# Token shift, gated recurrence, routed experts and two layer norms

A Trainium2 kernel in Tile, and a series of changes to it. Each change is traced through the code, then its result is given.

phase_project multiplies the tokens by w_in as three F32R products per tile and writes the results to DRAM. phase_rwkv then walks 32 units, each being 256 tokens of one of two groups of three head pairs, and every unit has four chunks of 64 tokens. The generators load, prep, merge, chunk, post and others are cut into pieces whose places are sorted to give the code order, and Tile derives slots and semaphores from it. In chunk, h picks one of the two banks of PA (pza and pzu) and of PR (pzr), and the chunk's parity picks the half of the partitions. phase_out, phase_moe and phase_final follow with the output product, routing, experts and the last norm.

## The inputs

The reference program's inputs, by name, type and shape:

~~~text
x: float32 [1, 4096, 1024]
w_in: float32 [1, 1024, 2816]
pool_w: float32 [1, 4, 64, 64]
pool_scale: float32 [1, 256]
mu_shift: float32 [1, 2560]
w0: float32 [1, 768]
w_up: float32 [1, 64, 768]
a0: float32 [1, 768]
a_up: float32 [1, 64, 768]
g_up: float32 [1, 128, 768]
k_k: float32 [1, 768]
k_a: float32 [1, 768]
r_k: float32 [1, 12, 64]
lnx_g: float32 [1, 768]
lnx_b: float32 [1, 768]
w_out: float32 [1, 1024, 1024]
ln1_g: float32 [1, 1024]
ln1_b: float32 [1, 1024]
router_group: float32 [1, 1024, 4]
router_group_b: float32 [1, 4]
router_expert: float32 [1, 1024, 32]
router_expert_b: float32 [1, 32]
exp_gate: float32 [1, 32, 1024, 256]
exp_up: float32 [1, 32, 1024, 256]
exp_down: float32 [1, 32, 256, 1024]
ln2_g: float32 [1, 1024]
ln2_b: float32 [1, 1024]
~~~

## The kernel

This version passes the check below. Parts that the changes do not touch are left out, as marked.

~~~python
import math
from contextlib import ExitStack
import concourse.bass as bass
from concourse import mybir
F32 = mybir.dt.float32
F32R = mybir.dt.float32r
I32 = mybir.dt.int32
AF = mybir.ActivationFunctionType
OP = mybir.AluOpType
PSUM = bass.MemoryType.PSUM
D = 1024
S = 4096
KD = D // 128
NPAIR = 6
SEG = 512
CDEC = 0.5 * math.exp(-0.5)
ALPHA = 2.0 ** 0.25
def identity(nc, t, value=1.0):
    nc.gpsimd.memset(t, 0.0)
    nc.gpsimd.affine_select(out=t, in_=t, compare_op=OP.not_equal, fill=value, base=0,
                            pattern=[[-1, t.shape[1]]], channel_multiplier=1)
def phase_project(tc, A, rkv, lora, mixT):
# ... lines 23 to 26 left out
    NT = S // SEG
    QS = SEG // 128
    with ExitStack() as ctx:
        cst = ctx.enter_context(tc.tile_pool(name="pj_c", bufs=1))
        wst = ctx.enter_context(tc.tile_pool(name="pj_w", bufs=2))
        xp = ctx.enter_context(tc.tile_pool(name="pj_x", bufs=3))
        xtp = ctx.enter_context(tc.tile_pool(name="pj_xt", bufs=2))
        zp = ctx.enter_context(tc.tile_pool(name="pj_z", bufs=3))
        pacc = ctx.enter_context(tc.tile_pool(name="pj_acc", bufs=4, space=PSUM))
        ptr = ctx.enter_context(tc.tile_pool(name="pj_tr", bufs=3, space=PSUM))
        ident = cst.tile([128, 128], F32, name="pj_id")
        identity(nc, ident)
        muc = cst.tile([128, 20], F32, name="muc")
        nc.sync.dma_start(muc, mu.rearrange("l (c p) -> p (l c)", p=128))
        omu = cst.tile([128, 20], F32, name="omu")
        nc.vector.tensor_scalar(omu, muc, -1.0, 1.0, op0=OP.mult, op1=OP.add)
        carry = cst.tile([128, 20], F32, name="carry")
        nc.vector.memset(carry, 0.0)
        pw = cst.tile([128, 2, 128], F32, name="pw")
# ... lines 46 to 49 left out
        psc = cst.tile([128, 2], F32, name="psc")
        nc.sync.dma_start(psc, A["pool_scale"].rearrange("l (c p) -> p (l c)", p=128))
        invw = cst.tile([128, 2, SEG], F32, name="invw")
# ... lines 53 to 55 left out
        invw0 = cst.tile([128, 2, 16], F32, name="invw0")
# ... lines 57 to 60 left out
        H = 16
        pcar = cst.tile([128, 2, H], F32, name="pcar")
        nc.vector.memset(pcar, 0.0)
        def cols(g):
            c = [("l", 256 + 2304 + 128 * i, 18 + i) for i in range(2)] if g == 0 else \
                [("p", 128 * i, i) for i in range(2)]
            for j in range(3):
                c += [("z", 256 + 768 * j + 128 * p, 6 * j + p) for p in range(3 * g, 3 * g + 3)]
            return c
        wpool = ctx.enter_context(tc.tile_pool(name="pj_wr", bufs=1))
        for g in range(2):
# ... lines 72 to 74 left out
            def load_x(t):
                hi = xtp.tile([128, KD, SEG], F32R, name="xhi")
                lo = xtp.tile([128, KD, SEG], F32R, name="xlo")
                for q in range(QS):
                    xq = xp.tile([128, D], F32, name="xq")
                    nc.sync.dma_start(xq, x[t * SEG + q * 128:t * SEG + (q + 1) * 128, :])
                    qs = slice(q * 128, (q + 1) * 128)
                    for k0 in range(0, KD, 4):
                        pt = ptr.tile([128, 4, 128], F32, name="pt")
# ... lines 84 to 91 left out
            for i, (kind, c0, ix) in enumerate(ct):
                ws = wst.tile([128, KD, 128], F32, name="ws")
                nc.scalar.dma_start(ws, w_in[:, :, c0:c0 + 128])
                h = wpool.tile([128, KD, 128], F32R, name=f"wh{i}")
                l = wpool.tile([128, KD, 128], F32R, name=f"wl{i}")
# ... lines 97 to 100 left out
            for t in range(NT):
# ... lines 102 to 105 left out
                for i, (kind, c0, ix) in enumerate(ct):
                    if i in later:
                        later.pop(i)()
                    ps = pacc.tile([128, SEG], F32, name="acc")
                    for k in range(KD):
                        nc.tensor.matmul(ps, lhsT=whi[i][:, k, :], rhs=xhi[:, k, :], start=k == 0, stop=False)
                        nc.tensor.matmul(ps, lhsT=whi[i][:, k, :], rhs=xlo[:, k, :], start=False, stop=False)
                        nc.tensor.matmul(ps, lhsT=wlo[i][:, k, :], rhs=xhi[:, k, :], start=False, stop=k == KD - 1)
                    tok = slice(t * SEG, (t + 1) * SEG)
                    if kind == "p":
                        zb = zp.tile([128, H + SEG], F32, name="pzb", bufs=1)
# ... lines 117 to 119 left out
                        W = H + SEG
                        a = zp.tile([128, W], F32, name="pa", bufs=1)
                        b = zp.tile([128, W], F32, name="pb", bufs=1)
                        nc.vector.tensor_tensor(a[:, 1:], zb[:, 1:], zb[:, :W - 1], op=OP.add)
                        if ix == 0:
                            nc.vector.tensor_tensor(b[64:, 3:], a[64:, 3:], a[64:, 1:W - 2], op=OP.add)
                            nc.vector.tensor_copy(b[:64, 3:], a[:64, 3:])
                        else:
                            nc.vector.tensor_tensor(b[:, 3:], a[:, 3:], a[:, 1:W - 2], op=OP.add)
                            nc.vector.tensor_tensor(a[:, 7:], b[:, 7:], b[:, 3:W - 4], op=OP.add)
# ... lines 130 to 132 left out
                        if t == 0:
                            nc.vector.tensor_tensor(m[:, :16], m[:, :16], invw0[:, ix, :], op=OP.mult)
                            nc.vector.tensor_tensor(m[:, 16:], m[:, 16:], invw[:, ix, 16:], op=OP.mult)
                        else:
                            nc.vector.tensor_tensor(m, m, invw[:, ix, :], op=OP.mult)
                        nc.vector.tensor_tensor(m, m, zb[:, H:], op=OP.subtract)
                        def mix(ix=ix, m=m, tok=tok):
                            pp = pacc.tile([128, SEG], F32, name="acc")
                            nc.tensor.matmul(pp, lhsT=pw[:, ix, :], rhs=m, start=True, stop=True)
                            po = zp.tile([128, SEG], F32, name="po", bufs=1)
                            nc.scalar.activation(po, pp, AF.Copy, scale=psc[:, ix:ix + 1])
                            nc.sync.dma_start(mixT[ix * 128:(ix + 1) * 128, tok], po)
                        later[i + 3] = mix
                        continue
                    zm = zp.tile([128, SEG + 1], F32, name="zm")
# ... lines 148 to 150 left out
                    zo = zp.tile([128, SEG], F32, name="zo")
# ... lines 152 to 155 left out
                    if ix == 18:
                        nc.scalar.activation(zo[:64], zo[:64], AF.Tanh)
                    else:
                        nc.scalar.activation(zo, zo, AF.Tanh, scale=0.5)
                        nc.vector.tensor_scalar(zo, zo, 0.5, 0.5, op0=OP.mult, op1=OP.add)
                    zh = zp.tile([128, 2, SEG], F32R, name="zh", bufs=1)
# ... lines 162 to 164 left out
TT = 256
NC = TT // 64
NU = 2 * (S // TT)
CP = 3 * NC
ST = 24 * NC
LOAD = [-5, 92]
GATE = [-63]
PREP = [-76, -70, -67, -67, -62, -62, -55, -55, -48, -36, -31, -31, -30, -23, -17, -15, -15, -15, -13, -7, 3, 4, 7, 7, 7, 7, 8, 28, 30, 30]
BONUS = [7, 13, 19]
MERGE = [50, 82, 94, 94, 101, 101]
POST = [-2, -2, 11, 11, 20, 23, 35, 37, 49, 50, 57, 60, 62]
TAIL = [-1]
VALUES = [-43]
CHUNK = [0, 6, 12]
def phase_rwkv(tc, A, rkv, lora, mixT, gsc, dsc, rsc):
    nc = tc.nc
    with ExitStack() as ctx:
        cst = ctx.enter_context(tc.tile_pool(name="rw_c", bufs=1))
        ld = ctx.enter_context(tc.tile_pool(name="rw_l", bufs=2))
        un = ctx.enter_context(tc.tile_pool(name="rw_u", bufs=3))
        ptr = ctx.enter_context(tc.tile_pool(name="rw_pt", bufs=3, space=PSUM))
        pch = ctx.enter_context(tc.tile_pool(name="rw_pc", bufs=1, space=PSUM))
        units = {}
        lor = {}
        def load(n):
            t, g = divmod(n, 2)
            u = units[n] = {}
            tok = slice(t * TT, (t + 1) * TT)
            def get(j):
                x = u["rkv"[j]] = (un if j == 2 else ld).tile([128, 3, TT], F32, name="ld_" + "rkv"[j])
                nc.sync.dma_start(x, rkv[j][:, 3 * g:3 * g + 3, tok])
            get(0)
            get(1)
            if g == 0:
                lw = ld.tile([128, TT], F32R, name="lw")
                la = ld.tile([128, TT], F32R, name="la")
                for x, o in ((lw, 0), (la, 64)):
                    for i in range(2):
                        nc.sync.dma_start(x[64 * i:64 * i + 64].bitcast(F32), lora[0][o:o + 64, i, tok])
                lor[t] = [lw, la, None]
            yield
            get(2)
            yield
        lo, up = slice(0, 64), slice(64, 128)
        rc, ac = (lo, up), (up, lo)
        def split(name, src):
            n = src.shape[0]
            w = stg.tile([128, 768], F32, name=name)
            for o in range(0, 128, n):
                nc.scalar.dma_start(w[o:o + n], src)
            h = cst.tile([128, 768], F32R, name=name + "h")
            l = cst.tile([128, 768], F32R, name=name + "l")
            nc.scalar.activation(h, w, AF.Copy)
            nc.vector.tensor_tensor(l, w, h.bitcast(F32), op=OP.subtract)
            if n == 64:
                nc.vector.memset(l[64:].bitcast(F32), 0.0)
            return h, l
        brief = ctx.enter_context(ExitStack())
        stg = brief.enter_context(tc.tile_pool(name="rw_w", bufs=1))
# ... lines 224 to 226 left out
        ident = cst.tile([128, 128], F32, name="rw_id")
        identity(nc, ident)
        ones = cst.tile([128, 128], F32, name="ones")
        ones2 = cst.tile([128, 128], F32, name="ones2")
        cen = cst.tile([128, 128], F32, name="cen")
        avg = cst.tile([128, 128], F32, name="avg")
# ... lines 233 to 241 left out
        for j in range(2):
            mask = cst.tile([128, 128], F32, name=f"mask{j}")
# ... lines 244 to 249 left out
        smask = cst.tile([128, NC, 64], F32, name="smask")
        nc.vector.memset(smask, 1.0)
        nc.vector.memset(smask[:, :, 0:1], 0.0)
        eye = cst.tile([96, 16, 32], F32, name="eye")
        nc.gpsimd.memset(eye, 0.0)
        for f in (1, 0):
            e = eye if f else eye[:48]
            if f == 0:
                nc.gpsimd.memset(e, 0.0)
# ... lines 259 to 264 left out
        rows = stg.tile([len(vecs) * NPAIR, 128], F32, name="rows")
        for i, m in enumerate(vecs):
            ap = A[m] if len(A[m].shape) == 2 else A[m].rearrange("l h d -> l (h d)")
            nc.sync.dma_start(rows[i * NPAIR:(i + 1) * NPAIR], ap.rearrange("l (c p) -> (l c) p", p=128))
        ps = ptr.tile([128, len(vecs), NPAIR], F32, name="tr")
        nc.tensor.transpose(ps.rearrange("p a b -> p (a b)"), rows, ident[:len(vecs) * NPAIR, :len(vecs) * NPAIR])
        chans = cst.tile([128, len(vecs), NPAIR], F32, name="chans")
        nc.vector.tensor_copy(chans, ps)
        hw0, ha0, kkc, ka2, lg, lb, rkc = (chans[:, i, :] for i in range(len(vecs)))
        ka1 = cst.tile([128, NPAIR], F32, name="ka1")
# ... lines 275 to 277 left out
        P65 = cst.tile([128, CP, 65], F32, name="p65")
        nc.vector.memset(P65[:, :, 0:1], 1.0)
        def zeroed(name, shape, n):
            out = []
            for i in range(n):
                t = cst.tile(shape, F32, name=f"{name}{i}")
                (nc.gpsimd if len(out) % 2 else nc.vector).memset(t, 0.0)
                out.append(t)
            return out
        Us = zeroed("ut", [128, 2, CP // 2, 64], 2)
        RSs = [cst.tile([128, 2, 2, 3, 64], F32, name=f"rs{i}") for i in range(3)]
# ... lines 289 to 291 left out
        pr = ctx.enter_context(tc.tile_pool(name="rw_p", bufs=1))
        ch = ctx.enter_context(tc.tile_pool(name="rw_h", bufs=2))
        po = ctx.enter_context(tc.tile_pool(name="rw_o", bufs=1))
        def gate(t):
            lor[t][2] = ld.tile([128, 2, TT], F32R, name="lgt")
            nc.sync.dma_start(lor[t][2].bitcast(F32), lora[1][:, :, t * TT:(t + 1) * TT])
            yield
# ... lines 299 to 301 left out
        trio = lambda dt=F32: ptr.tile([128, 3, 128], dt, name="tr")
        duo = lambda: ptr.tile([128, 2, TT], F32, name="tr")
        def prep(n):
# ... lines 305 to 308 left out
            thw = pr.tile([128, 3, TT], F32, name="thw")
            tha = pr.tile([128, 3, TT], F32, name="tha")
            kx = pr.tile([128, 3, TT], F32, name="kx")
            sq = pr.tile([128, 3, TT], F32, name="sq")
# ... lines 313 to 333 left out
            rt = po.tile([128, 3, TT], F32, name="ysq")[:2]
            for p0, m in ((0, 2), (2, 1)):
                ps = duo()
                for p in range(m):
                    nc.tensor.matmul(ps[:, p, :], lhsT=ones2, rhs=sq[:, p0 + p, :], start=True, stop=True)
                nc.scalar.activation(rt[:, p0:p0 + m, :], ps[:2, :m, :], AF.Copy)
                yield
            nc.sync.dma_start(rsc[n], rt)
            yield
            rn = pr.tile([96, 32], F32, name="rn", bufs=2)
# ... lines 344 to 350 left out
            pc = u["pc"] = un.tile([128, CP], F32, name="pc", bufs=4)
# ... lines 352 to 360 left out
            AR = u["AR"] = un.tile([128, CP, 128], F32, name="ar")
# ... lines 362 to 371 left out
            KB = u["KB"] = un.tile([128, CP, 128], F32, name="kb")
# ... lines 373 to 381 left out
            G = u["G"] = un.tile([128, 2, CP, 128], F32, name="g")
            for c in range(NC):
                ps = [trio(), trio()]
                for p in range(3):
                    i = p * NC + c
                    for h, hs in enumerate((lo, up)):
                        nc.tensor.matmul(ps[h][:, p, :], lhsT=KB[hs, i, :], rhs=AR[hs, i, :], start=True, stop=True)
                for h in range(2):
                    nc.vector.tensor_tensor(G[:, h, c::NC, :], ps[h],
# ... lines 391 to 397 left out
        def bonus(n):
# ... lines 399 to 406 left out
            bv = u["bv"] = un.tile([128, 3, TT], F32, name="bv", bufs=4)
            for p0, m in ((0, 2), (2, 1)):
                ps = duo()
                for p in range(m):
                    nc.tensor.matmul(ps[:, p, :], lhsT=ones, rhs=k2[:, p0 + p, :], start=True, stop=True)
                nc.vector.tensor_tensor(bv[:, p0:p0 + m, :], ps[:, :m, :], v[:, p0:p0 + m, :], op=OP.mult)
                yield
        def invert(n, rn):
            e = nc.gpsimd
            G = pr.tile([96, 32, 32], F32, name="gi")
# ... lines 417 to 421 left out
            Dh = units[n]["D"] = pr.tile([96, 16, 32], F32, name="db", bufs=2)
            e.tensor_tensor(Dh, eye, rn.unsqueeze(1).to_broadcast([96, 16, 32]), op=OP.mult)
            e.tensor_tensor(G, G, rn.unsqueeze(1).to_broadcast([96, 32, 32]), op=OP.mult)
            tmp = pr.tile([96, 256], F32, name="tmp")
# ... lines 426 to 431 left out
        def merge(n):
            u = units[n]
            U = u["U"] = Us[n % 2]
# ... lines 435 to 444 left out
            W = ch.tile([128, CP, 32], F32, name="w", bufs=1)
            nc.vector.transpose(W[:96], Uf[:96, :, :32])
            yield
            G = u["G"].rearrange("p h (q j) t -> p j (h q) t", j=2)
            quarter = [(slice(a.start, a.start + 32), slice(a.start + 32, a.start + 64)) for a in ac]
            for s in range(2):
                ps = [ptr.tile([128, CP, 32], F32, name="tr") for _ in range(2)]
                for q in range(CP):
                    if q == CP // 2:
                        yield
                    for j in range(2):
                        q0, q1 = quarter[j]
                        if s == 0:
                            nc.tensor.matmul(ps[j][q1, q, :], lhsT=G[q0, j, q, q1], rhs=W[q0, q, :],
                                             start=True, stop=True)
                        else:
                            nc.tensor.matmul(ps[j][q0, q, :], lhsT=W[q1, q, :], rhs=Uf[q1, q, 32:],
                                             start=True, stop=True)
                for j in range(2):
                    q0, q1 = quarter[j]
                    if s == 0:
                        nc.scalar.activation(W[q1], ps[j][q1], AF.Copy)
                    else:
                        nc.vector.tensor_copy(Uf[q0, :, 32:], ps[j][q0])
                yield
        NM = NU * NC
        HP = [(h, p) for p in range(3) for h in range(2)]
        ops = {m: {} for m in range(NM + 2)}
        cur = [0, 0]
        PA = pch.tile([128, 2, 512], F32, name="pza")
        PR = pch.tile([128, 2, 512], F32, name="pzr")
        three = lambda x: x.rearrange("p h (a i) -> p h a i", i=64)
        pza, pzu, pzr = three(PA[:, :, :192]), three(PA[:, :, 192:384]), three(PR[:, :, :192])
        def tail(m):
            n, c = divmod(m, NC)
            u = units[n]
            T = ops[m]["T"] = ch.tile([128, 3, 128], F32, name="kbT")
            ps = trio()
            for p in range(3):
                nc.tensor.transpose(ps[:, p, :], u["KB"][:, p * NC + c, :], ident)
            nc.scalar.activation(T, ps, AF.Copy)
            yield
        def values(k):
            n, c = divmod(2 * k, NC)
            v = units[n]["v"]
            R = RSs[k % 3]
            ps = trio()
            for p in range(3):
                nc.tensor.matmul(ps[:, p, :], lhsT=v[:, p, c * 64:c * 64 + 128], rhs=cen, start=True, stop=True)
            for j in range(2):
                ops[2 * k + j]["R"] = R[:, j]
                nc.scalar.activation(R[rc[j], j], ps[rc[j]].rearrange("p a (h i) -> p h a i", i=64), AF.Copy)
            yield
        def fromk(m, q):
            if m >= NM:
                return
            n, c = divmod(m, NC)
            h, p = HP[q]
            j = c % 2
            nc.tensor.matmul(pza[ac[j], h, p, :], lhsT=units[n]["G"][rc[j], h, p * NC + c, ac[j]],
                             rhs=ops[m]["R"][rc[j], h, p, :], start=q < 2, stop=False, skip_group_check=True)
        def chunk(m):
            n, c = divmod(m, NC)
# ... lines 508 to 510 left out
            R, G, AR = o["R"], u["G"], u["AR"]
# ... lines 512 to 514 left out
            hs = (lo, up)
            some = HP if n > 1 or c else []
            for h, p in some:
                nc.tensor.matmul(pza[ac[j], h, p, :], lhsT=AR[hs[h], p * NC + c, ac[j]], rhs=St[hs[h], p, :],
                                 start=False, stop=True, skip_group_check=True)
            Z = ch.tile([128, 2, 3, 64], F32, name="z")
            nc.scalar.activation(Z[ac[j]], pza[ac[j]], AF.Copy)
            for h, p in some:
                nc.tensor.matmul(pzr[rc[j], h, p, :], lhsT=AR[hs[h], p * NC + c, rc[j]], rhs=St[hs[h], p, :],
                                 start=p == 0, stop=False, skip_group_check=True)
            yield
            for q, (h, p) in enumerate(HP):
                nc.tensor.matmul(pzu[ac[j], h, p, :], lhsT=u["U"][ac[j], h, p * (NC // 2) + c // 2, :],
                                 rhs=Z[ac[j], h, p, :], start=True, stop=True, skip_group_check=True)
                fromk(m + 1, q)
            nc.scalar.activation(R[ac[j]], pzu[ac[j]], AF.Copy)
            yield
            pn = pch.tile([128, 3, 64], F32, name="pn")
            for h, p in HP:
                nc.tensor.matmul(pn[hs[h], p, :], lhsT=o["T"][:, p, hs[h]], rhs=R[:, h, p, :], start=True, stop=True)
            pcb = u["pc"][:, c::NC].unsqueeze(2).to_broadcast([128, 3, 64])
            nc.vector.tensor_tensor(Sn, pn, St, op=OP.add)
            nc.vector.tensor_tensor(Sn, Sn, pcb, op=OP.mult)
            for h, p in HP:
                nc.tensor.matmul(pzr[rc[j], h, p, :], lhsT=G[:, h, p * NC + c, rc[j]], rhs=R[:, h, p, :],
                                 start=not some and p == 0, stop=True, skip_group_check=True)
            if c == 0:
                u["Y"] = po.tile([128, NC // 2, 3, 2, 64], F32, name="y", bufs=2)
# ... lines 543 to 546 left out
        def post(n):
            t, g = divmod(n, 2)
            u = units[n]
            Y = u["Y"].rearrange("p c a h i -> p (c a h) i")
            NH = NC * 3
            ysq = po.tile([128, 3, TT], F32, name="ysq").rearrange("p a (b i) -> p (a b) i", i=64)
            ss = po.tile([128, NH], F32, name="ss")
# ... lines 554 to 557 left out
            va = po.tile([128, NH], F32, name="va")
            yi = po.tile([128, NH], I32, name="yi")
            ra = po.tile([128, NH], F32, name="ra")
            tm = po.tile([128, NH], F32, name="tm")
# ... lines 562 to 573 left out
            yT = po.tile([128, 3, TT], F32, name="yT")
            for p in range(3):
                q = 3 * g + p
                ps = ptr.tile([128, TT], F32, name="tr")
# ... lines 578 to 596 left out
        pieces = []
        def put(gen, base, places):
            pieces.extend((base + x, gen) for x in places)
        def begin():
            next(values(0))
            for q in range(6):
                fromk(0, q)
            yield
        put(begin(), 0, [-5])
        for n in range(NU):
            if n:
                put(load(n), ST * (n - 3), LOAD)
            if n % 2 == 0:
                put(gate(n // 2), ST * (n + 1), GATE)
            put(prep(n), ST * (n - 2), PREP)
            put(bonus(n), ST * (n - 2), BONUS)
            put(merge(n), ST * (n - 1), MERGE)
            put(post(n), ST * (n + 1), POST)
            for m in range(n * NC, n * NC + NC):
                put(tail(m), ST // NC * m, TAIL)
                put(chunk(m), ST // NC * m, CHUNK)
                if m % 2 == 0 and m:
                    put(values(m // 2), ST // NC * m, VALUES)
        for _, gen in sorted(pieces, key=lambda x: x[0]):
            next(gen)
NE = 32
NG = 4
EG = 8
CAP = 4096
PAD = 128
BPE = CAP // 128
LAG = 1
BATCHES = [4] * 7 + [3, 1]
GIVEN = [4] * 2 + [3] * 14 + [2] * 16
def bcast_row(ap, n):
    return bass.AP(tensor=ap.tensor, offset=ap.offset, ap=[[0, 128], [1, n]])
def phase_out(tc, A, mixT, hrow, acc, tab, firstd, pland):
    nc = tc.nc
    x = A["x"].rearrange("b s d -> (b s) d")
    with ExitStack() as ctx:
        wop = ctx.enter_context(tc.tile_pool(name="o_wo", bufs=1))
        cst = ctx.enter_context(tc.tile_pool(name="o_c", bufs=1))
        wst = ctx.enter_context(tc.tile_pool(name="o_w", bufs=2))
        mp = ctx.enter_context(tc.tile_pool(name="o_m", bufs=3))
        hp = ctx.enter_context(tc.tile_pool(name="o_h", bufs=3))
        sm = ctx.enter_context(tc.tile_pool(name="o_s", bufs=2))
        pacc = ctx.enter_context(tc.tile_pool(name="o_pa", bufs=4, space=PSUM))
        ptr = ctx.enter_context(tc.tile_pool(name="o_pt", bufs=2, space=PSUM))
        prt = ctx.enter_context(tc.tile_pool(name="o_pr", bufs=2, space=PSUM))
        NQ = S // 128
        mv = mixT.rearrange("(k p) t -> p k t", p=128)
        state = {}
        def load(q):
            t0 = q * 128
            m = mp.tile([128, KD, 128], F32, name="m")
            mh = mp.tile([128, KD, 128], F32R, name="mh")
            ml = mp.tile([128, KD, 128], F32R, name="ml")
            nc.sync.dma_start(m, mv[:, :, t0:t0 + 128])
            nc.scalar.activation(mh, m, AF.Copy)
            nc.gpsimd.tensor_tensor(ml, m, mh.bitcast(F32), op=OP.subtract)
            xt = hp.tile([128, D], F32, name="o_x")
            nc.sync.dma_start(xt, x[t0:t0 + 128, :])
            h = hp.tile([128, D], F32, name="h")
            state[q] = mh, ml, xt, h
        load(0)
        wh, wl = [], []
        for k in range(KD):
            ws = wst.tile([128, D], F32, name="o_ws")
            nc.scalar.dma_start(ws, A["w_out"][0, k * 128:(k + 1) * 128, :])
            h = wop.tile([128, D], F32R, name=f"owh{k}")
            l = wop.tile([128, D], F32R, name=f"owl{k}")
# ... lines 668 to 671 left out
        ident = cst.tile([128, 128], F32, name="o_id")
        identity(nc, ident)
        before = cst.tile([128, 128], F32, name="before")
# ... lines 675 to 677 left out
        ones = cst.tile([128, 128], F32, name="o_ones")
        nc.vector.memset(ones, 1.0)
        g1 = wop.tile([128, D], F32, name="g1")
        b1 = wop.tile([128, D], F32, name="b1")
        nc.scalar.dma_start(g1, bcast_row(A["ln1_g"], D))
        nc.scalar.dma_start(b1, bcast_row(A["ln1_b"], D))
        wr = cst.tile([128, KD, NG + NE], F32, name="wr")
        nc.scalar.dma_start(wr[:, :, :NG], A["router_group"].rearrange("l (k p) e -> (l p) k e", p=128))
        nc.scalar.dma_start(wr[:, :, NG:], A["router_expert"].rearrange("l (k p) e -> (l p) k e", p=128))
        br = cst.tile([128, NG + NE], F32, name="br")
        nc.scalar.dma_start(br[:, :NG], bcast_row(A["router_group_b"], NG))
        nc.scalar.dma_start(br[:, NG:], bcast_row(A["router_expert_b"], NE))
        leps = cst.tile([128, 1], F32, name="o_eps")
        nc.vector.memset(leps, 1e-5)
        ii = cst.tile([128, NE], I32, name="ii")
        nc.gpsimd.iota(ii, pattern=[[1, NE]], base=0, channel_multiplier=0)
        iof = cst.tile([128, NE], F32, name="iof")
        nc.vector.tensor_copy(iof, ii)
        iom = cst.tile([128, EG], F32, name="iom")
        nc.vector.tensor_scalar(iom, iof[:, :EG], -float(EG), None, op0=OP.add)
        tok0 = cst.tile([128, 1], I32, name="tok0")
        nc.gpsimd.iota(tok0, pattern=[[0, 1]], base=0, channel_multiplier=1)
        run = cst.tile([128, NE], F32, name="run")
        nc.vector.memset(run, 0.0)
        z = cst.tile([128, D], F32, name="zrow")
# ... lines 703 to 705 left out
        ft = cst.tile([128, 128, 2], I32, name="ft")
# ... lines 707 to 711 left out
        def first(QB, eq, pos, n):
            t = sm.tile([128, QB, n], F32, name=f"first{n}")
            nc.vector.tensor_tensor(t, eq, iom[:, EG - n:].unsqueeze(1).to_broadcast([128, QB, n]), op=OP.mult)
            nc.vector.tensor_reduce(pos, t, axis=mybir.AxisListType.X, op=OP.min)
            nc.vector.tensor_scalar(pos, pos, float(n), None, op0=OP.add)
        def onehot(QB, out, pos, n):
            nc.vector.tensor_tensor(out, iof[:, :n].unsqueeze(1).to_broadcast([128, QB, n]),
                                    pos.unsqueeze(2).to_broadcast([128, QB, n]), op=OP.is_equal)
        scat = []
        X = mybir.AxisListType.X
        tie = cst.tile([128, NE], F32, name="tie")
        nc.vector.tensor_scalar(tie, iof, -1.0, float(NE - 1), op0=OP.mult, op1=OP.add)
        lead = cst.tile([128, NE], F32, name="lead")
        def keys():
            key = sm.tile([128, NE], F32, name="key")
            nc.vector.scalar_tensor_tensor(key, run, float(NE), tie, op0=OP.mult, op1=OP.add)
            return key
        def lead_expert():
            key = keys()
            top = sm.tile([128, 1], F32, name="top")
            nc.vector.tensor_reduce(top, key, axis=X, op=OP.max)
            nc.vector.tensor_scalar(lead, key, top, None, op0=OP.is_equal)
            t = sm.tile([128, NE], F32, name="leadt")
            nc.vector.tensor_tensor(t, lead, iof, op=OP.mult)
            nc.vector.tensor_reduce(top, t, axis=X, op=OP.add)
            ti = sm.tile([128, 1], I32, name="topi")
            nc.vector.tensor_copy(ti, top)
            nc.sync.dma_start(firstd, ti[:1])
        def plan():
            key = keys()
            nc.vector.scalar_tensor_tensor(key, lead, float(1 << 20), key, op0=OP.mult, op1=OP.add)
            gt = cst.tile([128, NE, NE], F32, name="gt")
            sq = [128, NE, NE]
            nc.vector.tensor_tensor(gt, key.unsqueeze(1).to_broadcast(sq), key.unsqueeze(2).to_broadcast(sq), op=OP.is_gt)
            rank = sm.tile([128, NE], F32, name="rank")
            nc.vector.tensor_reduce(rank, gt, axis=X, op=OP.add)
            pi = sm.tile([128, 1], I32, name="pi")
            nc.gpsimd.iota(pi, pattern=[[0, 1]], base=0, channel_multiplier=1)
            pf = sm.tile([128, 1], F32, name="pf")
            nc.vector.tensor_copy(pf, pi)
            eb = sm.tile([128, 4], F32, name="eb")
            t = sm.tile([128, NE], F32, name="plt")
            def pick(out, eq, val):
                nc.vector.tensor_tensor(t, eq, val, op=OP.mult)
                nc.vector.tensor_reduce(out, t, axis=X, op=OP.add)
            eq = sm.tile([128, NE], F32, name="pleq")
            nc.vector.tensor_scalar(eq, rank, pf, None, op0=OP.is_equal)
            pick(eb[:, 3:4], eq, iof)
            cap = sm.tile([128, NE], F32, name="cap")
# ... lines 761 to 763 left out
            nb = sm.tile([128, NE], F32, name="nb")
            nbi = sm.tile([128, NE], I32, name="nbi")
# ... lines 766 to 768 left out
            ov = sm.tile([128, NE], F32, name="ov")
# ... lines 770 to 772 left out
            cum = sm.tile([128, NE], F32, name="cum")
            nc.vector.tensor_tensor_scan(cum, ones[:, :NE], ov, 0.0, op0=OP.mult, op1=OP.add)
            le = sm.tile([128, NE], F32, name="le")
# ... lines 776 to 778 left out
            sel = sm.tile([128, 2], F32, name="sel")
# ... lines 780 to 787 left out
            ebi = sm.tile([128, 4], I32, name="ebi")
            nc.vector.tensor_copy(ebi, eb)
            nc.scalar.dma_start(pland, ebi)
        def route(q0, QB, L):
            q1 = lambda t: t.unsqueeze(2)
            gm = sm.tile([128, QB], F32, name="gm")
            ge = sm.tile([128, QB, NG], F32, name="ge")
            gs = sm.tile([128, QB], F32, name="gs")
# ... lines 796 to 801 left out
            eq = sm.tile([128, QB, NG], F32, name="eqg")
            nc.vector.tensor_tensor(eq, gl, gmb, op=OP.is_equal)
            gi = sm.tile([128, QB], F32, name="gi")
            first(QB, eq, gi, NG)
            G1 = sm.tile([128, QB, NG], F32, name="G1")
            onehot(QB, G1, gi, NG)
            el = sm.tile([128, QB, NG, EG], F32, name="el")
            nc.vector.tensor_tensor(el, L[:, :, NG:].rearrange("p q (g e) -> p q g e", e=EG),
                                    G1.unsqueeze(3).to_broadcast([128, QB, NG, EG]), op=OP.mult)
            es = sm.tile([128, QB, EG], F32, name="es")
            nc.vector.tensor_reduce(es, el.rearrange("p q g e -> p q e g"), axis=X, op=OP.add)
            mx, ix, O = [], [], []
            for s in range(2):
                m = sm.tile([128, QB], F32, name=f"m{s}")
                nc.vector.tensor_reduce(m, es, axis=X, op=OP.max)
                eq = sm.tile([128, QB, EG], F32, name="eqe")
                nc.vector.tensor_tensor(eq, es, q1(m).to_broadcast([128, QB, EG]), op=OP.is_equal)
                i = sm.tile([128, QB], F32, name=f"i{s}")
                first(QB, eq, i, EG)
                o = sm.tile([128, QB, EG], F32, name=f"o{s}")
# ... lines 822 to 827 left out
            W = sm.tile([128, QB, 2], F32, name="W")
            d = sm.tile([128, QB], F32, name="wd")
            nc.vector.tensor_tensor(d, mx[1], mx[0], op=OP.subtract)
            nc.scalar.activation(d, d, AF.Exp)
            den = sm.tile([128, QB], F32, name="den")
# ... lines 833 to 835 left out
            E = [sm.tile([128, QB, NE], F32, name=f"E{s}") for s in range(2)]
# ... lines 837 to 840 left out
            both = sm.tile([128, QB, NE], F32, name="both")
# ... lines 842 to 844 left out
            pr = prt.tile([128, 2, QB, NE], F32, name="prt")
            nc.tensor.matmul(flat(pr[:, 0]), lhsT=before, rhs=flat(both), start=True, stop=True)
            nc.tensor.matmul(flat(pr[:, 1]), lhsT=ones, rhs=flat(both), start=True, stop=True)
            rk = sm.tile([128, QB, NE], F32, name="rk")
            for q in range(QB):
                nc.vector.tensor_tensor(rk[:, q, :], pr[:, 0, q, :], run, op=OP.add)
                nc.vector.tensor_tensor(run, run, pr[:, 1, q, :], op=OP.add)
            ids = sm.tile([128, 2, QB, 1], I32, name="ids")
            row = sm.tile([128, 2, QB, 2], I32, name="row")
            for s in range(2):
                t = sm.tile([128, QB, NE], F32, name="rke")
                r = sm.tile([128, QB], F32, name="rks")
# ... lines 857 to 875 left out
        def product(q, n):
            mh, ml, xt, h = state[q]
            ns = slice(n * 512, n * 512 + 512)
            ps = pacc.tile([128, 512], F32, name="o_ps")
            for k in range(KD):
                for i, (a, w) in enumerate(((mh, wh), (ml, wh), (mh, wl))):
                    nc.tensor.matmul(ps, lhsT=a[:, k, :], rhs=w[k][:, ns],
                                     start=k == 0 and i == 0, stop=k == KD - 1 and i == 2)
            nc.vector.scalar_tensor_tensor(h[:, ns], xt[:, ns], ALPHA, ps, op0=OP.mult, op1=OP.add)
        def norm(q):
            h = state[q][3]
            t0 = q * 128
            ln_rows(nc, sm, h, leps, g1, b1)
            nc.sync.dma_start(hrow[t0:t0 + 128, :], h)
            ah = hp.tile([128, D], F32, name="ah")
            nc.scalar.activation(ah, h, AF.Copy, scale=ALPHA)
            nc.sync.dma_start(acc[t0:t0 + 128, :], ah)
        def turn(q):
            h = state[q][3]
            hT = hp.tile([128, KD, 128], F32, name="hT")
            for k0 in range(0, KD, 4):
                pt = ptr.tile([128, 4, 128], F32, name="o_pt")
                for k in range(4):
                    nc.tensor.transpose(pt[:, k, :], h[:, (k0 + k) * 128:(k0 + k + 1) * 128], ident)
                nc.scalar.activation(hT[:, k0:k0 + 4, :], pt, AF.Copy)
            state[q] = hT
        def logits(q):
            hT = state.pop(q)
            if q in begin:
                state["L"] = q, begin[q], sm.tile([128, begin[q], NG + NE], F32, name="L")
            q0, QB, L = state["L"]
            pl = prt.tile([128, NG + NE], F32, name="prt")
            for k in range(KD):
                nc.tensor.matmul(pl, lhsT=hT[:, k, :], rhs=wr[:, k, :], start=k == 0, stop=k == KD - 1)
            nc.vector.tensor_tensor(L[:, q - q0, :], pl, br, op=OP.add)
            if q == q0 + QB - 1:
                state["route"] = route(q0, QB, L)
                next(state["route"])
# ... lines 914 to 931 left out
def ln_rows(nc, sm, h, leps, g, b):
    st = sm.tile([128, 2, 6], F32, name="ln_st")
    for n in range(2):
        nc.vector.bn_stats(st[:, n, :], h[:, n * 512:n * 512 + 512])
    mv = sm.tile([128, 2], F32, name="ln_mv")
    nc.vector.bn_aggr(mv, st)
    rs = sm.tile([128, 1], F32, name="ln_rs")
    nc.scalar.activation(rs, mv[:, 1:2], AF.Ln, bias=leps)
    nc.scalar.activation(rs, rs, AF.Exp, scale=-0.5)
    nc.vector.scalar_tensor_tensor(h, h, mv[:, 0:1], g, op0=OP.subtract, op1=OP.mult)
    nc.vector.scalar_tensor_tensor(h, h, rs, b, op0=OP.mult, op1=OP.add)
DE = 256
NF = DE // 128
def phase_moe(tc, A, hrow, acc, tab, firstd, pland):
# ... lines 946 to 951 left out
    KM = GIVEN[0]
    with ExitStack() as ctx:
        cst = ctx.enter_context(tc.tile_pool(name="m_c", bufs=1))
        wst = ctx.enter_context(tc.tile_pool(name="m_ws", bufs=4))
        wsp = [ctx.enter_context(tc.tile_pool(name=f"m_w{i}", bufs=1)) for i in range(2)]
        xp = ctx.enter_context(tc.tile_pool(name="m_x", bufs=2))
        hp = ctx.enter_context(tc.tile_pool(name="m_h", bufs=2))
        pg = ctx.enter_context(tc.tile_pool(name="m_pg", bufs=3, space=PSUM))
        py = ctx.enter_context(tc.tile_pool(name="m_py", bufs=3, space=PSUM))
        ptr = ctx.enter_context(tc.tile_pool(name="m_pt", bufs=2, space=PSUM))
        ident = cst.tile([128, 128], F32, name="m_id")
        identity(nc, ident)
        eng = nc.sync
        frow = cst.tile([1, 1], I32, name="frow")
        eng.dma_start(frow, firstd)
        orow = cst.tile([1, 128, 4], I32, name="orow")
        one = lambda ap: ap.rearrange("e p k f -> (e p) k f")
        shape = {"g": [128, KD, DE], "u": [128, KD, DE], "d": [128, NF, D]}
        def fetch(r, behind=()):
# ... lines 971 to 975 left out
            ix = xp.tile([128, KM, 2], I32, name="ix", bufs=3)
# ... lines 977 to 979 left out
            for n, src in (("g", wg), ("u", wu), ("d", wd)):
                hi[n] = wsp[r % 2].tile(shape[n], F32R, name="wh_" + n)
                lo[n] = wsp[r % 2].tile(shape[n], F32R, name="wl_" + n)
                half = shape[n][1] // 2
                for s in (slice(0, half), slice(half, 2 * half)):
                    w = wst.tile([128, half, shape[n][2]], F32, name="ws")
# ... lines 986 to 992 left out
        def gather(ix):
            xg = xp.tile([128, D], F32, name="xg", bufs=3)
            nc.gpsimd.indirect_dma_start(out=xg, out_offset=None, in_=hrow,
                                         in_offset=bass.IndirectOffsetOnAxis(ap=ix[:, 0:1], axis=0))
            return xg
        def scatter(ix, y):
            nc.gpsimd.indirect_dma_start(out=acc, out_offset=bass.IndirectOffsetOnAxis(ap=ix[:, 0:1], axis=0),
                                         in_=y, in_offset=None, compute_op=OP.add)
        def turn(xg, store):
            for k0 in range(0, KD, 4):
                pt = ptr.tile([128, 4, 128], F32, name="m_pt")
                for k in range(4):
                    nc.tensor.transpose(pt[:, k, :], xg[:, (k0 + k) * 128:(k0 + k + 1) * 128], ident)
                store(slice(k0, k0 + 4), pt)
        last = []
        def rows(r, ix):
            xh = xp.tile([128, KD, KM * 128], F32R, name="xh", bufs=1)
            xl = xp.tile([128, KD, KM * 128], F32R, name="xl", bufs=1)
            for b in range(GIVEN[r]):
                bs = slice(b * 128, (b + 1) * 128)
                def store(ks, pt):
                    last[:] = [nc.scalar.activation(xh[:, ks, bs], pt, AF.Copy).ins,
                               nc.vector.tensor_tensor(xl[:, ks, bs], pt, xh[:, ks, bs].bitcast(F32),
                                                       op=OP.subtract).ins]
                turn(gather(ix[:, b]), store)
            return xh, xl
        def hidden(r, hi, lo, xh, xl):
            N = 128 * GIVEN[r]
            out = []
            for f in range(NF):
                fs = slice(f * 128, (f + 1) * 128)
                ps = []
                for n in "gu":
                    p = pg.tile([128, 512], F32, name="p_gu")
# ... lines 1027 to 1031 left out
                sg = hp.tile([128, KM * 128], F32, name="sg")
                nc.scalar.activation(sg[:, :N], ps[0][:, :N], AF.Silu)
                nc.vector.tensor_tensor(sg[:, :N], ps[1][:, :N], sg[:, :N], op=OP.mult)
                a = hp.tile([128, KM * 128], F32R, name=f"hh{f}")
                c = hp.tile([128, KM * 128], F32R, name=f"hl{f}")
# ... lines 1037 to 1040 left out
        def weigh(ps, ix):
            y = hp.tile([128, D], F32, name="y")
            for n, p in enumerate(ps):
                nc.scalar.activation(y[:, n * 512:n * 512 + 512], p, AF.Copy, scale=ix[:, 1:2].bitcast(F32))
            scatter(ix, y)
        def down(r, ix, hi, lo, hid):
            ps = {}
            def part(j, f):
                b, n = divmod(j, 2)
                if f == 0:
                    ps[j] = py.tile([128, 512], F32, name="p_y")
                a, c = hid[f]
                for i, (x, w) in enumerate(((a, hi), (c, hi), (a, lo))):
                    nc.tensor.matmul(ps[j], lhsT=x[:, b * 128:b * 128 + 128], rhs=w["d"][:, f, n * 512:n * 512 + 512],
                                     start=f == 0 and i == 0, stop=f == NF - 1 and i == 2)
            J = 2 * GIVEN[r]
# ... lines 1057 to 1075 left out
        with tc.For_i(0, n) as i:
            er = eng.value_load(orow[0:1, bass.ds(i, 1), 0:1], min_val=0, max_val=NE - 1)
            br = eng.value_load(orow[0:1, bass.ds(i, 1), 1:2], min_val=0, max_val=NE * BPE - 1)
            ix = xp.tile([128, 2], I32, name="ixo")
            eng.dma_start(ix, tv[bass.ds(br, 1)].rearrange("a p c -> (a p) c"))
            w = {}
            for m, src in (("g", wg), ("u", wu), ("d", wd)):
                w[m] = wsp[0].tile(shape[m], F32R, name="wh_" + m).bitcast(F32)
                eng.dma_start(w[m], one(src[bass.ds(er, 1)]))
            xT = xp.tile([128, KD, KM * 128], F32R, name="xh", bufs=1).bitcast(F32)
            turn(gather(ix), lambda ks, pt: nc.scalar.activation(xT[:, ks, :128], pt, AF.Copy))
            hid = hp.tile([128, KM * 128], F32, name="sg")
            for f in range(NF):
                fs = slice(f * 128, (f + 1) * 128)
                ps = []
                for m in "gu":
                    p = pg.tile([128, 512], F32, name="p_gu")
# ... lines 1093 to 1099 left out
            for m in range(2):
                p = py.tile([128, 512], F32, name="p_y")
# ... lines 1102 to 1106 left out
GROUPS = [2, 2, 4, 8, 8, 6, 2]
def phase_final(tc, A, acc, out):
    nc = tc.nc
    o = out.rearrange("b s d -> (b s) d")
    with ExitStack() as ctx:
        cst = ctx.enter_context(tc.tile_pool(name="f_c", bufs=1))
        hp = ctx.enter_context(tc.tile_pool(name="f_h", bufs=24))
        sm = ctx.enter_context(tc.tile_pool(name="f_s", bufs=3))
        g2 = cst.tile([128, D], F32, name="g2")
        b2 = cst.tile([128, D], F32, name="b2")
        nc.scalar.dma_start(g2, bcast_row(A["ln2_g"], D))
        nc.scalar.dma_start(b2, bcast_row(A["ln2_b"], D))
        leps = cst.tile([128, 1], F32, name="f_eps")
        nc.vector.memset(leps, 1e-5)
        t = 0
        for n in GROUPS:
            st = sm.tile([128, n, 2, 6], F32, name="f_st")
            mv = sm.tile([128, n, 2], F32, name="f_mv")
            rs = sm.tile([128, n], F32, name="f_rs")
            mr = sm.tile([128, n], F32, name="f_mr")
            hs = []
            for i in range(n):
                h = hp.tile([128, D], F32, name="f_h")
# ... lines 1130 to 1143 left out
def body(tc, A, out):
    with tc.tile_pool(name="dram", bufs=1, space=bass.MemoryType.DRAM) as dp:
        rkv = [dp.tile([128, NPAIR, S], F32, name=f"d_rkv{j}") for j in range(3)]
        lora = [dp.tile([128, 2, S], F32, name=f"d_lora{i}") for i in range(2)]
        mixT = dp.tile([D, S], F32, name="d_mix")
        gsc = dp.tile([NU, 2, CP, 64, 64], F32, name="d_gsc")
        dsc = dp.tile([NU, 2 * 2 * CP, 32, 32], F32, name="d_dsc")
        rsc = dp.tile([NU, 2, 3, TT], F32, name="d_rsc")
        hrow = dp.tile([S + PAD, D], F32, name="d_h")
        acc = dp.tile([S + PAD, D], F32, name="d_acc")
        tab = dp.tile([NE * CAP, 2], I32, name="d_tab")
        first = dp.tile([1, 1], I32, name="d_first")
        plan = dp.tile([128, 4], I32, name="d_plan")
# ... lines 1157 to 1161 left out
_INS = ["x", "w_in", "pool_w", "pool_scale", "mu_shift", "w0", "w_up", "a0", "a_up", "g_up", "k_k", "k_a", "r_k",
        "lnx_g", "lnx_b", "w_out", "ln1_g", "ln1_b", "router_group", "router_group_b", "router_expert",
        "router_expert_b", "exp_gate", "exp_up", "exp_down", "ln2_g", "ln2_b"]
_OUT = (1, S, D)
def kernel(**inputs):
# ... lines 1167 to 1172 left out
    for name in _INS:
        a = _np.ascontiguousarray(inputs[name])
        arrays[f"in_{name}_dram"] = a
        args[name] = nc.dram_tensor(f"in_{name}_dram", a.shape, mybir.dt.from_np(a.dtype), kind="ExternalInput").ap()
    out = nc.dram_tensor("out_0_dram", _OUT, F32, kind="ExternalOutput").ap()
# ... lines 1178 to 1182 left out
~~~

## The check

Each version is built for the chip and then run in the instruction-level simulator with its race detector on. The run must end, and the outputs must be finite and agree with the reference within bounds. A version can fail by a data race (a PSUM bank conflict among them), a semaphore race, a deadlock, NaN or inf, wrong values, a read of memory that it has not written, or a refusal by the build. The simulator fills memory that was never written with NaN and refuses most reads of bytes that still belong to an earlier tile. Tile gives a tile its slot at its first write; tiles of one tag take their slots in the order in which the code first writes them, while other ready work may be reordered; a deadlock over slots is found when the kernel is built.

## Change 1, to the kernel above

~~~diff
--- before.py
+++ after.py
@@ -537,7 +537,7 @@
             nc.vector.tensor_tensor(Sn, Sn, pcb, op=OP.mult)
             for h, p in HP:
                 nc.tensor.matmul(pzr[rc[j], h, p, :], lhsT=G[:, h, p * NC + c, rc[j]], rhs=R[:, h, p, :],
-                                 start=not some and p == 0, stop=True, skip_group_check=True)
+                                 start=False, stop=True, skip_group_check=True)
             if c == 0:
                 u["Y"] = po.tile([128, NC // 2, 3, 2, 64], F32, name="y", bufs=2)
             if j:
@@ -599,10 +599,8 @@
             pieces.extend((base + x, gen) for x in places)
         def begin():
             next(values(0))
-            for q in range(6):
-                fromk(0, q)
-            yield
-        put(begin(), 0, [-5])
+            yield
+        put(begin(), 0, [-1])
         for n in range(NU):
             if n:
                 put(load(n), ST * (n - 3), LOAD)
~~~

The readout matmuls into pzr now always carry start=False, and begin no longer calls fromk for chunk 0 and moves to place -1. Two things are to be checked: whether pza[ac[0]] holds chunk 0's fromk products when Z copies it, and whether a start=True matmul opens pzr in each chunk whose some is empty.

Chunk m calls `fromk(m + 1, q)`, so chunk 0's calls fill pza for chunk 1, in the other half. The six `fromk(0, q)` calls stood in begin; the diff deletes them and puts nothing in their place. Chunk 0 has n = 0 and c = 0, so `some` is empty and the state products into pza are absent too. `nc.scalar.activation(Z[ac[j]], pza[ac[j]], AF.Copy)` then reads rows 64 to 127 of both banks of PA without chunk 0's products in them.

rw_pt takes 3 banks and rw_pc takes 2 + 2 + 1, all 8 of PSUM. phase_project's `acc` and `pt` tiles held 4 + 3 = 7. At least one of PA's two banks therefore still belongs to a phase_project tile, and the read is refused. A chip would give Z that stale data.

The second place is faulty as well: chunks 0 and 4 open pzr with no start=True, and chunk 4 adds to chunk 2's sums. That comes only with the readouts, later in the chunk, so chunk 0's read is met first.

Verdict: it reads memory that it has not written, or goes out of bounds.

Result: the version read memory that it had not written, or went out of bounds.

~~~text
RuntimeError: Attempt to read data for psum tensor pza_7389 (id: 322) accessed memory that's potentially conflicting with
  - pt_6482 (line 83, 
~~~

## Change 2, to the kernel above

This one passes the check and is taken as given; a later change starts from it.

~~~diff
--- before.py
+++ after.py
@@ -167,15 +167,15 @@
 NU = 2 * (S // TT)
 CP = 3 * NC
 ST = 24 * NC
-LOAD = [-5, 92]
-GATE = [-63]
-PREP = [-76, -70, -67, -67, -62, -62, -55, -55, -48, -36, -31, -31, -30, -23, -17, -15, -15, -15, -13, -7, 3, 4, 7, 7, 7, 7, 8, 28, 30, 30]
-BONUS = [7, 13, 19]
-MERGE = [50, 82, 94, 94, 101, 101]
-POST = [-2, -2, 11, 11, 20, 23, 35, 37, 49, 50, 57, 60, 62]
-TAIL = [-1]
-VALUES = [-43]
-CHUNK = [0, 6, 12]
+LOAD = [2, 81]
+GATE = [-59]
+PREP = [-71, -70, -69, -66, -64, -60, -57, -54, -53, -52, -45, -44, -40, -36, -23, -21, -18, -15, -12, -10, -6, -4, -2, -1, 0, 4, 12, 28, 36, 38]
+BONUS = [2, 18, 19]
+MERGE = [52, 70, 74, 74, 84, 84]
+POST = [4, 12, 13, 20, 24, 28, 36, 49, 50, 51, 60, 66, 67]
+TAIL = [-4]
+VALUES = [-27]
+CHUNK = [0, 8, 16]
 def phase_rwkv(tc, A, rkv, lora, mixT, gsc, dsc, rsc):
     nc = tc.nc
     with ExitStack() as ctx:
~~~

## Change 3, on top of change 2

~~~diff
--- before.py
+++ after.py
@@ -519,7 +519,8 @@
                                  start=False, stop=True, skip_group_check=True)
             Z = ch.tile([128, 2, 3, 64], F32, name="z")
             nc.scalar.activation(Z[ac[j]], pza[ac[j]], AF.Copy)
-            for h, p in some:
+            for h, p in HP:
+                h = 1 - h
                 nc.tensor.matmul(pzr[rc[j], h, p, :], lhsT=AR[hs[h], p * NC + c, rc[j]], rhs=St[hs[h], p, :],
                                  start=p == 0, stop=False, skip_group_check=True)
             yield
@@ -537,7 +538,7 @@
             nc.vector.tensor_tensor(Sn, Sn, pcb, op=OP.mult)
             for h, p in HP:
                 nc.tensor.matmul(pzr[rc[j], h, p, :], lhsT=G[:, h, p * NC + c, rc[j]], rhs=R[:, h, p, :],
-                                 start=not some and p == 0, stop=True, skip_group_check=True)
+                                 start=False, stop=True, skip_group_check=True)
             if c == 0:
                 u["Y"] = po.tile([128, NC // 2, 3, 2, 64], F32, name="y", bufs=2)
             if j:
~~~

The state products into pzr now run in every chunk, with h taken in swapped order, and the readout matmuls always carry start=False. Two things are to be checked: whether both banks of pzr get their p == 0 start=True matmul before any other product of that chunk, and whether St is zero in the first chunk of units 0 and 1.

HP runs (0,0), (1,0), (0,1), (1,1), (0,2), (1,2) as (h, p), and `h = 1 - h` makes it (1,0), (0,0), (1,1) and so on. Since h is the bank of PR, the first product in each bank is its p == 0 one, with start=True. These stand before the first `yield`, the readouts after the second, and the Trainium skill's page "TensorE: Matmul & The Clock Gate" states that matmuls start and complete in program order. Tile gives two matmuls into one bank of a tile queue order, so their code order holds. Each clear covers its bank on the half `rc[j]`, p == 1 and p == 2 overwrite there, and the readouts add. Chunk 2's old sums cannot enter chunk 4.

`some` is empty only at c = 0 of units 0 and 1, the two groups at t = 0, which no token precedes. `nc.vector.tensor_tensor(Sn, pn, St, op=OP.add)` has no test of `some`. The version it starts from already carries that St into the later chunks of its group while leaving it out of pzr. It agrees with the reference, so St must be zero there. AR is already written, since prep reads all of it in `rhs=AR[hs, i, :]`, so the added products are zero and the readout sums are unchanged.

Verdict: it passes the check.

Result: the version passed the check.

## Change 4, on top of change 3

~~~diff
--- before.py
+++ after.py
@@ -538,7 +538,7 @@
             nc.vector.tensor_tensor(Sn, Sn, pcb, op=OP.mult)
             for h, p in HP:
                 nc.tensor.matmul(pzr[rc[j], h, p, :], lhsT=G[:, h, p * NC + c, rc[j]], rhs=R[:, h, p, :],
-                                 start=False, stop=True, skip_group_check=True)
+                                 start=not some and p == 0, stop=True, skip_group_check=True)
             if c == 0:
                 u["Y"] = po.tile([128, NC // 2, 3, 2, 64], F32, name="y", bufs=2)
             if j:
~~~

The readout matmuls into pzr again carry start=True at p == 0 when some is empty, while the state products before them still run in every chunk. Two things are to be checked: whether the state products that this second start=True discards are all zero, and whether each bank's p == 0 readout is issued before its p == 1 and p == 2 readouts.

In chunks 0 and 4 `some` is empty, so `start=not some and p == 0` is true for (0,0) and (1,0). Each such matmul clears the written bits of its whole bank on the half `rc[j]`, which drops all six state products of that chunk. They hold nothing that is needed: units 0 and 1 are the two groups at t = 0, before any state exists. The unconditional `nc.vector.tensor_tensor(Sn, pn, St, op=OP.add)` would carry any nonzero St of these chunks onward while the readout ignored it. The kernel above, which issues no state product here, is correct with G times R alone.

The readout loop keeps HP unswapped, so bank 0 sees p = 0, 1, 2 and bank 1 the same. The clear is each bank's first readout; p = 1 and p = 2 then find clear bits and overwrite the dropped products, so no readout is wiped. In the other 126 of the 128 chunks `not some` is False, and the readouts add to state products that p == 0 opened in both banks.

Verdict: it passes the check.

Result: the version passed the check.

## Change 5, to the kernel above

~~~diff
--- before.py
+++ after.py
@@ -519,7 +519,8 @@
                                  start=False, stop=True, skip_group_check=True)
             Z = ch.tile([128, 2, 3, 64], F32, name="z")
             nc.scalar.activation(Z[ac[j]], pza[ac[j]], AF.Copy)
-            for h, p in some:
+            for h, p in HP:
+                h = 1 - h
                 nc.tensor.matmul(pzr[rc[j], h, p, :], lhsT=AR[hs[h], p * NC + c, rc[j]], rhs=St[hs[h], p, :],
                                  start=p == 0, stop=False, skip_group_check=True)
             yield
~~~

The state products into pzr now run in every chunk, with h taken in swapped order, while the readout keeps start=True at p == 0 when some is empty. Two things are to be checked: whether St contributes nothing to pzr in chunks where the readout clears the bank again, and whether in each bank that clearing precedes every readout product that must survive.

Chunks 0 and 4 are the two with an empty `some`, and they now issue six state products into pzr. Both operands are already written: prep reads all of AR in `rhs=AR[hs, i, :]`, and the same chunk already reads St in `nc.vector.tensor_tensor(Sn, pn, St, op=OP.add)`. Later in the chunk the readout has `start=not some and p == 0` true for (0,0) and (1,0). The Trainium skill's page "PSUM — Partial Sum Buffer" states that such a matmul clears the bits of its whole bank on the quadrants it writes. Every state product lies in those banks and in the same half `rc[j]`, so St contributes nothing.

The readout follows HP: (0,0), (1,0), then p = 1, then p = 2. Each bank's clear is its first readout, and the p = 1 and p = 2 readouts overwrite where the bits are clear. The sums are G times R alone.

In the other 126 chunks the swapped order starts (1,0), (0,0), so each bank is still opened at p == 0 and the readouts add to it.

Verdict: it passes the check.

Result: the version passed the check.
